# A change to a kernel

A Trainium2 kernel in raw Bass for eight cores. Each change is traced through the code before it is run; then its result is given, and at the end why.

## The inputs

From the reference program:

~~~python
D_MODEL = 1024
BATCH = 1
SEQ = 1024
DEPTH = 2
N_MIXERS = 4
HEAD_DIM = 64
N_HEADS = D_MODEL // HEAD_DIM
D_FF = 4 * D_MODEL
Q_BLOCK = 128
ROPE_THETA = 500000.0
ROT_DIM = HEAD_DIM // 4
RMS_EPS = 1e-6
NEG_INF = -1e30
FORCE_SCORE = 1e9
POOL_WINDOWS = (2, 4, 8, 16)
POOL_GROUP = D_MODEL // len(POOL_WINDOWS)
CONV_WIDTH = 3
NSA_KV_HEADS = 4
NSA_GROUP = N_HEADS // NSA_KV_HEADS
CMP_BLOCK = 32
CMP_STRIDE = 16
SLC_BLOCK = 64
SLC_TOPK = 16
WIN = 512
CMP_HIDDEN = 256
kernel_name = "hybrid_fox_pool_conv_nsa_trunk"
~~~

The reference program's inputs, by name, type and shape, before any split over the cores:

~~~text
x: float32 [1, 1024, 1024]
positions: int32 [1024]
l0_norm_mix: float32 [1024]
l0_fox_w_qkv: float32 [1024, 3072]
l0_fox_w_f: float32 [1024, 16]
l0_fox_b_f: float32 [16]
l0_fox_w_o: float32 [1024, 1024]
l0_norm_mlp: float32 [1024]
l0_mlp_w1: float32 [1024, 4096]
l0_mlp_w2: float32 [4096, 1024]
l1_norm_mix: float32 [1024]
l1_pool_w: float32 [4, 256, 256]
l1_pool_scale: float32 [1024]
l1_norm_mlp: float32 [1024]
l1_mlp_w1: float32 [1024, 4096]
l1_mlp_w2: float32 [4096, 1024]
l2_norm_mix: float32 [1024]
l2_conv_w_in: float32 [1024, 3072]
l2_conv_w: float32 [3, 1024]
l2_conv_w_out: float32 [1024, 1024]
l2_norm_mlp: float32 [1024]
l2_mlp_w1: float32 [1024, 4096]
l2_mlp_w2: float32 [4096, 1024]
l3_norm_mix: float32 [1024]
l3_nsa_w_in: float32 [1024, 2608]
l3_nsa_cmp_pe_k: float32 [32, 64]
l3_nsa_cmp_w1_k: float32 [2048, 256]
l3_nsa_cmp_w2_k: float32 [256, 64]
l3_nsa_cmp_pe_v: float32 [32, 64]
l3_nsa_cmp_w1_v: float32 [2048, 256]
l3_nsa_cmp_w2_v: float32 [256, 64]
l3_nsa_w_o: float32 [1024, 1024]
l3_norm_mlp: float32 [1024]
l3_mlp_w1: float32 [1024, 4096]
l3_mlp_w2: float32 [4096, 1024]
final_norm: float32 [1024]
~~~

## The kernel

This version passes the check below. Parts that the changes do not touch are left out, as marked.

~~~python
from contextlib import ExitStack
import numpy as np
import concourse.bass as bass
from concourse import mybir
F32 = mybir.dt.float32
F32R = mybir.dt.float32r
ACT = mybir.ActivationFunctionType
ALU = mybir.AluOpType
CORES = 8
T = 1024
D = 1024
P = 128
KD = D // P
HEADS = 16
HD = 64
PAIRS = HEADS // 2
FF = 4096
NF = FF // P
WINDOWS = (2, 4, 8, 16)
HALO = max(WINDOWS)
OWN = T // CORES
QN = OWN + HALO
Q2 = 2 * QN
FIRST_Q = T - QN
NT = T // P
HALF = 512
VQ = 256
VG = VQ + HEADS
V0_ORDER = (4, 5, 6, 7, 0, 1, 2, 3)
X_PIECES = [(0, HALF, HALF + 2 * P), (0, HALF + 2 * P, T), (0, 0, HALF)] + [(k, 0, T) for k in range(1, KD)]
FIRST_PIECES = len(X_PIECES) - KD + 1
SCALE = HD ** -0.5
EPS = 1e-6
NEG = -1e30
KB = 1024
ARENA = 206 * KB
RING_A, RING_B = 4, 16
SQ_BUFS = 3
STAT_BEHIND = 0
SPLIT_AHEAD = 14
STAT_AT = 14
O_EARLY = 2
O_AHEAD = 5
O_LAST = 4
GROUP = HALF // P
STACK = (slice(0, HALO), slice(32, 32 + HALO), slice(64, 64 + HALO))
STACKED = STACK[2].stop
GROUPS = NF // GROUP
FIRST_GROUPS = 3
KPAIRS = KD // 2
POOL_AT = 6
POOL_EARLY = 1
POOL_BEFORE_STAT = 2
WINDOWS_AHEAD = 4
FIRST_LIMIT = 8
FIRST_AHEAD = 2
UP1_AHEAD = 15
TAIL_AHEAD = 8
def unit_order():
    order = [("k", 0), ("q", 0)]
    for p in range(PAIRS - 1):
        order += [("q", p + 1), ("k", p + 1)]
        if p in (2, 4):
            order += [("v", p // 2, 0), ("v", p // 2, 1)]
    order += [("v", 3, 0), ("v", 3, 1)]
    order += [("o", j) for j in range(KD)]
    order += [("up0", f) for f in range(NF)]
    for j in range(KD):
        order += [("dn0", j, part) for part in range(NF // KD)]
        if j == POOL_AT:
            order.append(("pool", 0))
    order.append(("pool", 1))
    order += [("up1", c, kk) for kk in range(KPAIRS) for c in range(FIRST_GROUPS)]
# ... lines 74 to 79 left out
UNITS = unit_order()
U = {name: n for n, name in enumerate(UNITS)}
FIRST_B = U["o", 0]
UP1_ORDER = [name for name in UNITS if name[0] == "up1"]
def build(nc, weights, w_vg, x_t, x_own, b_f, gains, pool_scale, key_cols, mask, tri_in, ident_in, band_in, band_halo_in,
          gain_out, out):
    ctx = ExitStack()
    with ctx:
        def sem(name):
            return ctx.enter_context(nc.semaphore(name))
        base = (nc.sbuf_base + 31) // 32 * 32
        ctx.enter_context(nc.sbuf_tensor("arena", [P, ARENA // 4], F32))
        def at(name, shape, dt, off):
            return nc.alloc_sbuf_tensor_at(name, shape, dt, offset=base + off)
        ident = at("ident", [P, P], F32, 0)
        ident_r = at("ident_r", [P, P], F32R, 512)
        ones = at("ones", [P, P], F32, 1024)
# ... lines 97 to 100 left out
        band = at("window_band", [P, len(WINDOWS) * OWN], F32, 4512)
# ... lines 102 to 109 left out
        GT = NT * HEADS
# ... lines 111 to 114 left out
        XG = 16 * KB
        xg = at("x_gain_parts", [P, 2 * KD * T], F32R, XG)
        VK = 80 * KB
# ... lines 118 to 123 left out
        RA = 112 * KB
        LP = 144 * KB
        x_stage = [at(f"x_stage{k}", [P, T], F32, LP + 4 * KB * k) for k in range(KD)]
        vg_raw = at("w_vg_raw", [P, KD * VG], F32, RA)
        vg_lo = at("w_vg_lo", [P, KD * VG], F32R, RA)
        vg_hi = at("w_vg_hi", [P, KD * VG], F32R, RA + 4 * KD * VG)
        mask_f32 = at("mask_f32", [P, 2 * Q2], F32, LP + 33 * KB)
        logit = [at(f"logit{i}", [P, NT * Q2], F32, LP + 9216 * i) for i in range(2)]
        p_lo = [at(f"p_lo{i}", [P, NT * Q2], F32R, LP + 9216 * i) for i in range(2)]
        p_hi = [at(f"p_hi{i}", [P, NT * Q2], F32R, LP + 18432 + 9216 * i) for i in range(2)]
        max_tmp = [at(f"max_tmp{i}", [P, NT * Q2 // 2], F32, LP + 18432 + 9216 * i) for i in range(2)]
        OT = 180 * KB
        o_t = at("attn_out_parts", [P, PAIRS * Q2], F32R, OT)
        HT = 189 * KB
        q_hi = [at(f"q_hi{i}", [P, Q2], F32R, HT + 1152 * i) for i in range(2)]
        q_lo = [at(f"q_lo{i}", [P, Q2], F32R, HT + 2304 + 1152 * i) for i in range(2)]
        SC = HT + 4608
        sum_tmp = at("sum_tmp", [P, NT * Q2 // 2], F32, SC)
        max_all = at("max_all", [P, Q2], F32, SC + 4608)
        rstd_row = at("rstd_row", [P, QN], F32, SC + 5760)
        sum_own = at("sum_own", [P, QN], F32, SC + 6912)
        row_inv = at("row_inv", [P, QN], F32, SC + 7488)
        o_f32 = at("attn_out_f32", [P, QN], F32, SC + 8064)
        q_half = at("q_half", [P, QN], F32, SC + 8640)
        q_f32 = at("q_f32", [P, QN], F32, SC + 9216)
        diag = at("rstd_diagonals", [P, 2 * P], F32, SC)
        h_t = at("h_parts", [P, KD * Q2], F32R, HT)
        g_t = at("pool_in_parts", [P, KD * Q2], F32R, OT)
        hid = at("hidden_parts", [P, NF * Q2], F32R, LP)
        z_hi, z_lo = (at(n, [P, D], F32R, HT + 4 * KB * i) for i, n in enumerate(("pool_z_hi", "pool_z_lo")))
        m_t = at("mlp1_in_parts", [P, KD * 2 * OWN], F32R, LP)
        band_hi, band_lo = (at(n, [P, len(WINDOWS) * OWN], F32R, LP + 8 * KB + 2 * KB * i) for i, n in enumerate(
            ("window_band_hi", "window_band_lo")))
        band_stack = at("window_band_halo_parts", [STACKED, len(WINDOWS) * HALO], F32R, LP + 12 * KB)
        hid1 = [at(f"hidden_parts_1_{i}", [P, GROUP * 2 * OWN], F32R, LP + 18 * KB + 4 * KB * i) for i in range(3)]
        gain_row = at("gain_row", [P, D], F32, LP + 32 * KB)
        hid_nat = [at(f"hidden_nat{i}", [P, HALF], F32, OT + 2 * KB * i) for i in range(3)]
        x_nat = at("x_nat", [P, D], F32, HT)
        y_nat = at("y_nat", [P, D], F32, HT + 4 * KB)
        S2 = 198 * KB
        half_sb = [at(f"half_sb{i}", [P, 2 * QN], F32, S2 + 1152 * i) for i in range(2)]
        act_sb = [at(f"act_sb{i}", [P, 2 * QN], F32, S2 + 2304 + 1152 * i) for i in range(3)]
        both_sb = at("down_halves", [P, 2 * QN], F32, S2)
        z_stack = [at(f"pool_z_halo_parts{g}", [STACKED, 2 * P], F32R, off) for g, off in enumerate(
            (S2 + 1152, S2 + 3200, S2 + 6400, 1536))]
        y_sq = at("y_squares", [P, HALF], F32, S2)
        st_row = at("rstd_own_row", [P, QN], F32, S2 + 5760)
        st_ms = at("own_mean_square", [P, QN], F32, 1536)
        def ring_slot(n, off):
            return (at(f"w_raw{n}", [P, 1024], F32, off), at(f"w_lo{n}", [P, 1024], F32R, off),
                    at(f"w_hi{n}", [P, 1024], F32R, off + 4 * KB))
# ... lines 175 to 179 left out
        slot_q0 = ring_slot("q0", LP + 18432)
        def slot_of(u):
            if u == 1:
                return slot_q0
            return ring_a[(u + RING_A - 1) % RING_A] if u < FIRST_B else ring_b[(u - FIRST_B) % RING_B]
        ps = ctx.enter_context(nc.psum_tensor("acc", [P, 8 * HALF], F32))
        def bank(b, n=HALF):
            return ps[:, b * HALF:b * HALF + n]
        ident_s, mask_s, gains_s, bf_s, tri_s = (sem(n) for n in ("ident_in", "mask_in", "gains_in", "bf_in", "tri_in"))
        keys_s, pscale_s, band_s, band_halo_s, xr_s, gout_s = (sem(n) for n in (
            "keys_in", "pscale_in", "band_in", "band_halo_in", "residual_in", "gain_row_in"))
        x_in = [sem(f"x_in{i}") for i in range(len(X_PIECES))]
        vg_in = [sem(f"w_vg_in{i}") for i in range(KD)]
        vg_hi_done, vg_lo_done = sem("w_vg_hi"), sem("w_vg_lo")
        w_in_a = [sem(f"w_in_a{i}") for i in range(RING_A)]
        w_in_b = [sem(f"w_in_b{i}") for i in range(RING_B)]
        w_hi, w_lo, dn0_used, up1_used, dn1_used = (sem(n) for n in ("w_hi", "w_lo", "dn0_used", "up1_used", "dn1_used"))
        consts_ready, q_zeroed, e_zeroed = sem("consts_ready"), sem("q_zeroed"), sem("e_zeroed")
        xg_hi, xg_lo, sq_done, sq_added = sem("xg_hi"), sem("xg_lo"), sem("sq_done"), sem("sq_added")
        stat_full, ms_done, rt_done, newton, rstd_done = (sem(n) for n in ("stat_full", "ms_done", "rt_done", "newton",
                                                                            "rstd_done"))
        diag_done, row_full, row_done = sem("diag_done"), sem("row_full"), sem("row_done")
        gate_step, gate_act = sem("gate_step"), sem("gate_act")
        col_full, ncol_done = sem("col_full"), sem("ncol_done")
        proj_full = sem("proj_full")
        v_hi_done, v_lo_done = sem("v_hi_done"), sem("v_lo_done")
        scale_done, k_hi_done, k_lo_done = sem("scale_done"), sem("k_hi_done"), sem("k_lo_done")
        q_half_done, q_step, q_hi_done, q_lo_done = (sem(n) for n in ("q_half_done", "q_step", "q_hi_done", "q_lo_done"))
        s_full, s_used = sem("s_full"), sem("s_used")
        max_step, max_done, sub_done, exp_done = sem("max_step"), sem("max_done"), sem("sub_done"), sem("exp_done")
        p_hi_done, p_lo_done = sem("p_hi_done"), sem("p_lo_done")
        sum_step, sum_full, sum_packed, inv_done = sem("sum_step"), sem("sum_full"), sem("sum_packed"), sem("inv_done")
        pv_full, o_done, o_hi_done, o_lo_done = sem("pv_full"), sem("o_done"), sem("o_hi_done"), sem("o_lo_done")
        o_full, dn0_full, z_full = sem("o_full"), sem("dn0_full"), sem("z_full")
        x1_step, x2_step, x3_done = sem("x1_step"), sem("x2_step"), sem("x3_done")
        h_hi, h_lo, g_hi, g_lo, m_hi, m_lo = (sem(n) for n in ("h_hi", "h_lo", "g_hi", "g_lo", "m_hi", "m_lo"))
        sq1_step, sq2_done, sq2_added, sq3_done = (sem(n) for n in ("sq1_step", "sq2_done", "sq2_added", "sq3_done"))
# ... lines 217 to 221 left out
        z_hi_done, z_lo_done, z_twice_done, band_hi_done, band_lo_done, pooled = (sem(n) for n in (
            "z_hi_done", "z_lo_done", "z_twice_done", "band_hi_done", "band_lo_done", "pooled"))
# ... lines 224 to 235 left out
        PROJ = {name: n for n, name in enumerate(proj)}
        K1_BANK, COL_BANK = 3, 7
        LATER_V_BANKS = (4, 5, 0, 1, 2, 3, 4, 5)
        V_PAIR = {1: 2, 2: 4, 3: PAIRS - 1}
# ... lines 240 to 247 left out
        def proj_bank(n):
            return proj_banks[n]
        PV_BANKS = [6] * (PAIRS - 1) + [4]
        O_BANKS, DN0_BANKS = tuple(range(KD)), (6, 7)
        O_STAT_BANK, DN0_STAT_BANKS, POOL_STAT_BANK = 7, (4, 5), 5
        def z_psum(g):
            return bank(g)[:, 0:2 * P], bank(g)[0:HALO, 2 * P:4 * P]
        def pooled_psum(j):
            return bank(4 + j % 4, P)
        BAND_HALVES = [slice(i * 2 * OWN, (i + 1) * 2 * OWN) for i in range(2)]
        SS = VG + 16
        def xr_cols(j, first=0):
            return slice(j * QN + first, (j + 1) * QN)
        def tokens3(a, n, j0, j1, c0, c1):
            return a[:, :].rearrange("p (k n) -> p k n", n=n)[:, j0:j1, c0:c1]
        def up_banks(i):
            v = ps[:, 2 * (i % 3) * HALF:(2 * (i % 3) + 2) * HALF].rearrange("p (b n) -> p b n", n=HALF)
            return v[:, :, 0:QN], v[:, :, QN:Q2]
# ... lines 266 to 303 left out
        LIMIT = split_limits()
        @block.sync
        def _(sp):
            def load_unit(u):
                if u < FIRST_B:
                    if u >= RING_A:
                        sp.wait_ge(*used(u - RING_A))
                    elif u == 1:
                        sp.wait_ge(sq_done, KD - 1)
                        sp.wait_ge(xg_lo, FIRST_PIECES + KD - 2)
                    elif u:
                        sp.wait_ge(proj_full, NT)
                    s = w_in_a[(u + RING_A - 1) % RING_A]
                else:
                    b = u - FIRST_B
                    if b < 2:
                        sp.wait_ge(*used(u - RING_A))
                    elif b == 2:
                        sp.wait_ge(row_done, 1)
                    elif b == 3:
                        sp.wait_ge(s_full, NT * PAIRS)
                    elif b < RING_B - 2:
                        sp.wait_ge(proj_full, len(proj))
                    elif b < RING_B:
                        sp.wait_ge(pv_full, PAIRS)
                    else:
                        sp.wait_ge(*used(u - RING_B))
                    s = w_in_b[b % RING_B]
                sp.dma_start(slot_of(u)[0][:, :], weights[u]).then_inc(s, 16)
            for n, (k, c0, c1) in enumerate(X_PIECES):
                sp.dma_start(x_stage[k][:, c0:c1], x_t[k][:, c0:c1]).then_inc(x_in[n], 16)
                if k:
                    c = slice(k * VG, (k + 1) * VG)
                    sp.dma_start(vg_raw[:, c], w_vg[k]).then_inc(vg_in[k], 16)
            load_unit(0)
            sp.dma_start(ident[:, :], ident_in).then_inc(ident_s, 16)
            sp.dma_start(mask_f32[:, :], mask).then_inc(mask_s, 16)
            sp.dma_start(bf_sb[:, :], b_f.to_broadcast([P, HEADS])).then_inc(bf_s, 16)
            sp.dma_start(keys_sb[:, :], key_cols).then_inc(keys_s, 16)
            sp.dma_start(tri[:, :], tri_in).then_inc(tri_s, 16)
            sp.dma_start(pscale_sb[:, :], pool_scale).then_inc(pscale_s, 16)
            sp.dma_start(band[:, :], band_in).then_inc(band_s, 16)
            sp.dma_start(band_halo[:, :], band_halo_in).then_inc(band_halo_s, 16)
            for u in range(1, RING_A):
                load_unit(u)
            for u in range(RING_A, len(UNITS)):
                load_unit(u)
                if u == RING_A + 1:
                    sp.wait_ge(ncol_done, 1)
                    sp.dma_start(xr[:, :], x_own).then_inc(xr_s, 16)
                if u == U["up1", FIRST_GROUPS, 0]:
                    sp.wait_ge(dn0_full, KD)
                    sp.dma_start(gain_row[:, :], gain_out.to_broadcast([P, D])).then_inc(gout_s, 16)
            for i in range(2):
                sp.wait_ge(y_done[i], 1)
                sp.dma_start(out[:, i * HALF:(i + 1) * HALF], y_nat[:, i * HALF:(i + 1) * HALF]).then_inc(y_out[i], 16)
            for i in range(2):
                sp.wait_ge(y_out[i], 16)
        @block.gpsimd
        def _(gp):
            gp.memset(ones[:, :], 1.0).then_inc(consts_ready, 1)
            for i in range(2):
                gp.memset(q_hi[i][:, :].bitcast(F32), 0.0).then_inc(q_zeroed, 1)
                gp.memset(q_lo[i][:, :].bitcast(F32), 0.0).then_inc(q_zeroed, 1)
            gp.memset(gate_e[:, 0:HEADS], 0.0).then_inc(e_zeroed, 1)
            for p in range(PAIRS):
                gp.wait_ge(max_step, 3 * p + 3)
                gp.partition_all_reduce(max_all[:, :], max_tmp[p % 2][:, 0:Q2], P, bass.bass_isa.ReduceOp.max).then_inc(max_done, 1)
            n = KD * QN
            gp.wait_ge(x1_step, 2 * KD)
            gp.wait_ge(up_full, 4)
            gp.tensor_tensor(sq_r[:, :], xr[:, :], xr[:, :], ALU.mult).then_inc(sq1_step, 1)
            for step in range(3):
                n //= 2
                gp.wait_ge(sq1_step, step + 1)
                gp.tensor_tensor(sq_r[:, 0:n], sq_r[:, 0:n], sq_r[:, n:2 * n], ALU.add).then_inc(sq1_step, 1)
            gp.wait_ge(hid_lo, NF // 2)
            gp.wait_ge(inv1_step, 2)
            for g in range(len(WINDOWS)):
                gp.memset(z_stack[g][:, :].bitcast(F32), 0.0).then_inc(stacks_zeroed, 1)
            for j in range(1, KD - 1):
                if j == 1:
                    gp.wait_ge(sq2_done, 1)
                else:
                    gp.wait_ge(sq2_added, j - 1)
                gp.wait_ge(sq2_done, j + 1)
                gp.tensor_tensor(sq_r[:, 0:QN], sq_r[:, 0:QN], sq_r[:, j * QN:(j + 1) * QN], ALU.add).then_inc(sq2_added, 1)
            gp.wait_ge(dn0_full, KD)
            gp.memset(band_stack[:, :].bitcast(F32), 0.0).then_inc(stacks_zeroed, 1)
        def split_wait(eng, u):
            if u < FIRST_B:
                eng.wait_ge(w_in_a[(u + RING_A - 1) % RING_A], 16 * (u // RING_A + 1))
            else:
                b = u - FIRST_B
                eng.wait_ge(w_in_b[b % RING_B], 16 * (b // RING_B + 1))
        @block.scalar
        def _(act):
            split_at = [0]
            def split_until(n):
                for u in range(split_at[0], min(n, len(UNITS))):
                    raw, _, hi = slot_of(u)
                    split_wait(act, u)
                    act.activation(hi[:, :], raw[:, :], ACT.Copy).then_inc(w_hi, 1)
                    split_at[0] = u + 1
            def root(i, n, ms, rt):
                act.wait_ge(ms_done, i + 1)
                act.activation(rt[:, 0:n], ms[:, 0:n], ACT.Sqrt).then_inc(rt_done, 1)
            def v_part(q, t):
                n = PROJ["v", q, t]
                act.wait_ge(proj_full, n + 1)
                if q == 0:
                    act.wait_ge(gate_step, 1 if t >= 4 else 2)
                elif t == 0:
                    act.wait_ge(pv_full, 2 * q)
                act.activation(v_hi[:, t * VQ:(t + 1) * VQ], bank(proj_bank(n), VQ), ACT.Copy,
                               scale=rstd_col[:, t:t + 1]).then_inc(v_hi_done, 1)
            def k_part(p, c):
                n = PROJ["k", p, c]
                act.wait_ge(proj_full, n + 1)
                act.activation(k_hi[:, c * HALF:(c + 1) * HALF], bank(proj_bank(n)), ACT.Copy).then_inc(k_hi_done, 1)
            def q_halves(p):
                n = PROJ["q", p]
                act.wait_ge(proj_full, n + 1)
                if p:
                    act.wait_ge(q_step, 2 * p - 1)
                act.activation(q_half[:, :], ps[:, proj_bank(n) * HALF + QN:proj_bank(n) * HALF + Q2], ACT.Copy).then_inc(q_half_done, 1)
            def q_high(p):
                act.wait_ge(q_step, 2 * p + 2)
                if p == 0:
                    act.wait_ge(q_zeroed, 4)
                for half in range(2):
                    r = slice(half * HD, (half + 1) * HD)
                    act.activation(q_hi[p % 2][r, half * QN:(half + 1) * QN], q_f32[r, :], ACT.Copy).then_inc(q_hi_done, 1)
            act.dma_start(gain_sb[:, :], gains).then_inc(gains_s, 16)
            act.dma_start(vg_raw[:, 0:VG], w_vg[0]).then_inc(vg_in[0], 16)
            act.wait_ge(consts_ready, 1)
            act.activation(fin[:, 6:7], ones[:, 0:1], ACT.Sqrt).then_inc(consts_ready, 1)
            act.wait_ge(gains_s, 16)
            for n, (k, c0, c1) in enumerate(X_PIECES):
                act.wait_ge(x_in[n], 16)
                act.activation(xg[:, k * T + c0:k * T + c1], x_stage[k][:, c0:c1], ACT.Copy, scale=gain_sb[:, k:k + 1]).then_inc(xg_hi, 1)
                if n == 0 or k:
                    c = slice(k * VG, (k + 1) * VG)
                    act.wait_ge(vg_in[k], 16)
                    act.activation(vg_hi[:, c], vg_raw[:, c], ACT.Copy).then_inc(vg_hi_done, 1)
                if n < FIRST_PIECES - 1:
                    continue
# ... lines 451 to 476 left out
            def logits(p, t):
                s = NT * p + t
                act.wait_ge(s_full, s + 1)
                for half in range(2):
                    c0 = (s % 4) * HALF + half * QN
                    act.activation(logit[p % 2][:, t * Q2 + half * QN:t * Q2 + (half + 1) * QN], ps[:, c0:c0 + QN], ACT.Identity,
                                   bias=ncol[:, t * HEADS + 2 * p + half:t * HEADS + 2 * p + half + 1],
                                   scale=key_scale[:, t:t + 1]).then_inc(s_used, 1)
            def pack_sums(pair):
                act.wait_ge(sum_full, pair + 1)
                if pair:
                    act.wait_ge(inv_done, pair)
                for half in range(2):
                    r = slice(half * HD, (half + 1) * HD)
                    act.activation(sum_own[r, :], bank(7)[r, half * QN:(half + 1) * QN], ACT.Copy).then_inc(sum_packed, 1)
            def attn_out(pair):
                act.wait_ge(o_done, 2 * pair + 2)
                act.activation(o_t[:, pair * Q2:pair * Q2 + QN], o_f32[:, :], ACT.Copy).then_inc(o_hi_done, 1)
            def probs(p, h):
                act.wait_ge(sub_done, 2 * p + h + 1)
                c = slice(h * NT * Q2 // 2, (h + 1) * NT * Q2 // 2)
                act.activation(logit[p % 2][:, c], logit[p % 2][:, c], ACT.Exp).then_inc(exp_done, 1)
            def prob_part(p, h):
                c = slice(h * NT * Q2 // 2, (h + 1) * NT * Q2 // 2)
                act.wait_ge(exp_done, 2 * p + h + 1)
                act.activation(p_hi[p % 2][:, c], logit[p % 2][:, c], ACT.Copy).then_inc(p_hi_done, 1)
# ... lines 503 to 512 left out
            q_halves(1)
            act.activation(fin[:, 6:7], ones[:, 0:1], ACT.Exp).then_inc(consts_ready, 1)
            q_high(1)
            split_until(7)
# ... lines 517 to 578 left out
            def hid_part(i):
                act.wait_ge(up_sq, i + 1)
                act.activation(tokens3(hid, Q2, 2 * i, 2 * i + 2, 0, QN), act_sb[i % 3][:, :].rearrange("p (b n) -> p b n", n=QN),
                               ACT.Copy).then_inc(hid_hi, 1)
            act.activation(fin[:, 6:7], ones[:, 0:1], ACT.Sqrt).then_inc(consts_ready, 1)
            for i in range(NF // 2):
                a = act_sb[i % 3]
# ... lines 586 to 598 left out
            def z_part(g):
                act.wait_ge(z_full, g + 1)
                act.wait_ge(stacks_zeroed, len(WINDOWS))
                own, halo = z_psum(g)
                act.activation(z_stack[g][STACK[0], :], halo, ACT.Copy).then_inc(z_hi_done, 1)
                act.activation(z_hi[:, g * 2 * P:(g + 1) * 2 * P], own, ACT.Copy).then_inc(z_hi_done, 1)
                act.wait_ge(z_hi_done, 2 * g + 1)
                act.activation(z_stack[g][STACK[2], :], z_stack[g][STACK[0], :].bitcast(F32), ACT.Copy).then_inc(z_twice_done, 1)
# ... lines 607 to 618 left out
            act.wait_ge(rstd_done, 2)
            act.wait_ge(band_s, 16)
            act.wait_ge(band_halo_s, 16)
            for c in BAND_HALVES:
                act.activation(band_hi[:, c], band[:, c], ACT.Copy, scale=pool_rstd[:, 0:1]).then_inc(band_hi_done, 1)
                if c.start == 0:
                    act.wait_ge(stacks_zeroed, len(WINDOWS) + 1)
# ... lines 626 to 636 left out
            for b in range(2):
                act.wait_ge(nat_full, b + 1)
                act.activation(x_nat[:, b * HALF:(b + 1) * HALF], bank(4 + b), ACT.Copy).then_inc(nat_done, 1)
            def positive(c):
                act.wait_ge(up1_used, UP1_ORDER.index(("up1", c, KPAIRS - 1)) + 1)
                if c >= 3:
                    act.wait_ge(turned, c - 2)
                act.activation(hid_nat[c % 3][:, :], bank(c % 4), ACT.Relu).then_inc(relu1, 1)
                act.wait_ge(relu1, c + 1)
                act.activation(hid_nat[c % 3][:, :], hid_nat[c % 3][:, :], ACT.Square).then_inc(sq1, 1)
            def hid1_part(c):
                act.wait_ge(turned, c + 1)
                if c >= 3:
                    act.wait_ge(dn1_used, GROUP * (c - 2))
                act.activation(tokens3(hid1[c % 3], 2 * OWN, 0, GROUP, 0, OWN), bank(4 + c % 2).rearrange("p (i n) -> p i n", n=OWN),
                               ACT.Copy).then_inc(hid1_hi, 1)
# ... lines 653 to 662 left out
            for b in range(2):
                act.wait_ge(y_sum, b + 1)
                act.activation(y_sq[:, :], y_nat[:, b * HALF:(b + 1) * HALF], ACT.Square, accum_out=fin[:, b:b + 1]).then_inc(ss_done, 1)
                if b == 0:
                    act.wait_ge(ss_done, 1)
# ... lines 668 to 670 left out
            act.wait_ge(y_gain, 1)
            act.activation(y_nat[:, 0:HALF], y_nat[:, 0:HALF], ACT.Copy, scale=fin[:, 6:7]).then_inc(y_done[0], 1)
        @block.vector
        def _(dve):
            split_at = [0]
            def split_until(n):
                for u in range(split_at[0], min(n, len(UNITS))):
                    raw, lo, hi = slot_of(u)
                    dve.wait_ge(w_hi, u + 1)
                    dve.tensor_tensor(lo[:, :], raw[:, :], hi[:, :].bitcast(F32), ALU.subtract).then_inc(w_lo, 1)
                    split_at[0] = u + 1
            def rstd(i, full, src, n, ms, rt, r0, nw, dst):
                dve.wait_ge(*full)
                dve.tensor_scalar(ms[:, 0:n], src, 1.0 / D, EPS, ALU.mult, ALU.add).then_inc(ms_done, 1)
                dve.wait_ge(rt_done, i + 1)
                dve.reciprocal(r0[:, 0:n], rt[:, 0:n]).then_inc(newton, 1)
# ... lines 687 to 694 left out
            def v_part(q, t):
                dve.wait_ge(v_hi_done, NT * q + (V0_ORDER.index(t) if q == 0 else t) + 1)
                c = slice(t * VQ, (t + 1) * VQ)
                dve.scalar_tensor_tensor(v_lo[:, c], bank(proj_bank(PROJ["v", q, t]), VQ), rstd_col[:, t:t + 1],
                                         v_hi[:, c].bitcast(F32), ALU.mult, ALU.subtract).then_inc(v_lo_done, 1)
            def k_part(p, c):
                dve.wait_ge(k_hi_done, 2 * p + c + 1)
                cols = slice(c * HALF, (c + 1) * HALF)
                dve.tensor_tensor(k_lo[:, cols], bank(proj_bank(PROJ["k", p, c])), k_hi[:, cols].bitcast(F32),
                                  ALU.subtract).then_inc(k_lo_done, 1)
            def q_scaled(p):
                dve.wait_ge(q_half_done, p + 1)
                dve.tensor_tensor(q_f32[:, :], bank(proj_bank(PROJ["q", p]), QN), q_half[:, :], ALU.add).then_inc(q_step, 1)
                dve.wait_ge(q_step, 2 * p + 1)
                if p == 0:
                    dve.wait_ge(row_done, 1)
                dve.tensor_tensor(q_f32[:, :], q_f32[:, :], rstd_row[:, :], ALU.mult).then_inc(q_step, 1)
            def q_low(p):
                for half in range(2):
                    r, c = slice(half * HD, (half + 1) * HD), slice(half * QN, (half + 1) * QN)
                    dve.wait_ge(q_hi_done, 2 * p + half + 1)
                    dve.tensor_tensor(q_lo[p % 2][r, c], q_f32[r, :], q_hi[p % 2][r, c].bitcast(F32), ALU.subtract).then_inc(q_lo_done, 1)
            def squares_sum(k):
                if k >= 2:
                    dve.wait_ge(sq_added, k - 1)
                dve.wait_ge(sq_done, k + 1)
                dve.tensor_tensor(sq_sum[:, :], (sq_x[0] if k == 1 else sq_sum)[:, :], sq_x[k % SQ_BUFS][:, :], ALU.add).then_inc(sq_added, 1)
            for n, (k, c0, c1) in enumerate(X_PIECES):
                dve.wait_ge(xg_hi, n + 1)
                dve.scalar_tensor_tensor(xg[:, (KD + k) * T + c0:(KD + k) * T + c1], x_stage[k][:, c0:c1], gain_sb[:, k:k + 1],
                                         xg[:, k * T + c0:k * T + c1].bitcast(F32), ALU.mult, ALU.subtract).then_inc(xg_lo, 1)
                if n == 0 or k:
                    c = slice(k * VG, (k + 1) * VG)
                    dve.wait_ge(vg_hi_done, k + 1)
                    dve.tensor_tensor(vg_lo[:, c], vg_raw[:, c], vg_hi[:, c].bitcast(F32), ALU.subtract).then_inc(vg_lo_done, 1)
                if k >= 2:
                    squares_sum(k - 1)
# ... lines 732 to 738 left out
            def gate_rows(t0, t1):
                dve.tensor_tensor(g3(gate_z)[:, t0:t1], ps[:, :].rearrange("p (t n) -> p t n", n=HALF)[:, t0:t1, VQ:VG],
                                  rstd_col[:, t0:t1].unsqueeze(2).broadcast_to([P, t1 - t0, HEADS]), ALU.mult).then_inc(gate_step, 1)
# ... lines 742 to 781 left out
            def inverse_sums(p):
                dve.wait_ge(sum_packed, 2 * p + 2)
                dve.reciprocal(row_inv[:, :], sum_own[:, :]).then_inc(inv_done, 1)
            def attn_out(p):
                dve.wait_ge(inv_done, p + 1)
                dve.wait_ge(pv_full, p + 1)
                if p:
                    dve.wait_ge(o_lo_done, p)
                for half in range(2):
                    r, c = slice(half * HD, (half + 1) * HD), slice(half * QN, (half + 1) * QN)
                    dve.tensor_tensor(o_f32[r, :], bank(PV_BANKS[p])[r, c], row_inv[r, :], ALU.mult).then_inc(o_done, 1)
            def attn_part(p):
                dve.wait_ge(o_hi_done, p + 1)
                dve.tensor_tensor(o_t[:, p * Q2 + QN:(p + 1) * Q2], o_f32[:, :], o_t[:, p * Q2:p * Q2 + QN].bitcast(F32),
                                  ALU.subtract).then_inc(o_lo_done, 1)
            def maximum(p):
                n = NT * Q2
                dve.wait_ge(s_used, 2 * NT * (p + 1))
                for step in range(3):
                    n //= 2
                    if step:
                        dve.wait_ge(max_step, 3 * p + step)
                    a = logit[p % 2] if step == 0 else max_tmp[p % 2]
                    dve.tensor_tensor(max_tmp[p % 2][:, 0:n], a[:, 0:n], a[:, n:2 * n], ALU.max).then_inc(max_step, 1)
            def shifted(p, h):
                dve.wait_ge(max_done, p + 1)
                v = logit[p % 2][:, :].rearrange("p (t n) -> p t n", n=Q2)[:, h * NT // 2:(h + 1) * NT // 2, :]
                dve.tensor_tensor(v, v, max_all[:, :].unsqueeze(1).broadcast_to([P, NT // 2, Q2]),
                                  ALU.subtract).then_inc(sub_done, 1)
            def sums(p):
                n = NT * Q2
                dve.wait_ge(exp_done, 2 * p + 2)
                if p:
                    dve.wait_ge(sum_full, p)
                for step in range(3):
                    n //= 2
                    if step:
                        dve.wait_ge(sum_step, 3 * p + step)
                    a = logit[p % 2] if step == 0 else sum_tmp
                    dve.tensor_tensor(sum_tmp[:, 0:n], a[:, 0:n], a[:, n:2 * n], ALU.add).then_inc(sum_step, 1)
            def prob_part(p, h):
                c = slice(h * NT * Q2 // 2, (h + 1) * NT * Q2 // 2)
                dve.wait_ge(p_hi_done, 2 * p + h + 1)
                dve.tensor_tensor(p_lo[p % 2][:, c], logit[p % 2][:, c], p_hi[p % 2][:, c].bitcast(F32), ALU.subtract).then_inc(p_lo_done, 1)
# ... lines 826 to 904 left out
            def hid_part(i):
                dve.wait_ge(hid_hi, i + 1)
                dve.tensor_tensor(tokens3(hid, Q2, 2 * i, 2 * i + 2, QN, Q2), act_sb[i % 3][:, :].rearrange("p (b n) -> p b n", n=QN),
                                  tokens3(hid, Q2, 2 * i, 2 * i + 2, 0, QN).bitcast(F32), ALU.subtract).then_inc(hid_lo, 1)
# ... lines 909 to 924 left out
            def z_part(g):
                own, halo = z_psum(g)
                c = slice(g * 2 * P, (g + 1) * 2 * P)
                dve.wait_ge(z_hi_done, 2 * g + 2)
                dve.tensor_tensor(z_lo[:, c], own, z_hi[:, c].bitcast(F32), ALU.subtract).then_inc(z_lo_done, 1)
                dve.tensor_tensor(z_stack[g][STACK[1], :], halo, z_stack[g][STACK[0], :].bitcast(F32), ALU.subtract).then_inc(z_lo_done, 1)
# ... lines 931 to 950 left out
            for i, c in enumerate(BAND_HALVES):
                dve.wait_ge(band_hi_done, 1 if i == 0 else 4)
                dve.scalar_tensor_tensor(band_lo[:, c], band[:, c], pool_rstd[:, 0:1], band_hi[:, c].bitcast(F32), ALU.mult,
                                         ALU.subtract).then_inc(band_lo_done, 1)
# ... lines 955 to 958 left out
            def m_part(j):
                dve.wait_ge(m_hi, j + 1)
                dve.scalar_tensor_tensor(m_t[:, j * 2 * OWN + OWN:(j + 1) * 2 * OWN], xr[:, xr_cols(j, HALO)],
                                         gain_sb[:, 3 * KD + j:3 * KD + j + 1], m_t[:, j * 2 * OWN:j * 2 * OWN + OWN].bitcast(F32),
                                         ALU.mult, ALU.subtract).then_inc(m_lo, 1)
# ... lines 964 to 974 left out
            def hid1_part(c):
                dve.wait_ge(hid1_hi, c + 1)
                h = hid1[c % 3]
                dve.tensor_tensor(tokens3(h, 2 * OWN, 0, GROUP, OWN, 2 * OWN), bank(4 + c % 2).rearrange("p (i n) -> p i n", n=OWN),
                                  tokens3(h, 2 * OWN, 0, GROUP, 0, OWN).bitcast(F32), ALU.subtract).then_inc(hid1_lo, 1)
# ... lines 980 to 1018 left out
        def _(pe):
            xg_hi_t = lambda k, c0, n: xg[:, k * T + c0:k * T + c0 + n]
            xg_lo_t = lambda k, c0, n: xg[:, (KD + k) * T + c0:(KD + k) * T + c0 + n]
            def bank_free(n):
# ... lines 1023 to 1031 left out
                name = proj[max(m for m in range(n) if proj_bank(m) == proj_bank(n))]
                pe.wait_ge(*{"v": lambda: (v_lo_done, NT * name[1] + (V0_ORDER.index(name[2]) if name[1] == 0 else name[2]) + 1),
                             "k": lambda: (k_lo_done, 2 * name[1] + name[2] + 1),
                             "q": lambda: (q_step, 2 * name[1] + 1)}[name[0]]())
# ... lines 1036 to 1050 left out
            def values(q, t):
                for k in range(KD):
                    value_step(q, t, k)
# ... lines 1054 to 1067 left out
            def keys(p, c):
                for k in range(KD):
                    key_step(p, c, k)
# ... lines 1071 to 1087 left out
            def sums(p):
                pe.wait_ge(sum_step, 3 * p + 3)
                if p:
                    pe.wait_ge(sum_packed, 2 * p)
                pe.matmul(bank(7, Q2), ones[:, :], sum_tmp[:, 0:Q2], start=True, stop=True).then_inc(sum_full, 1)
            def scores(p):
                pe.wait_ge(q_lo_done, 2 * p + 2)
                for t in range(NT):
# ... lines 1096 to 1113 left out
                    if p < PAIRS - 1:
                        key_step(p + 1, 0, t)
                    else:
                        for k in (t % 4 * 2, t % 4 * 2 + 1):
                            value_step(3, t // 4, k)
            def weighted_values(p):
                if PV_BANKS[p] in PV_BANKS[:p]:
                    pe.wait_ge(o_done, 2 * p)
                out_v = bank(PV_BANKS[p], Q2)
                for t in range(NT):
                    pe.wait_ge(v_lo_done, NT * (p // 2) + t + 1 if p > 1 else NT)
                    if t % 4 == 0:
                        pe.wait_ge(p_lo_done, 2 * p + t // 4 + 1)
                    v, q = slice(t * VQ + p % 2 * P, t * VQ + (p % 2 + 1) * P), slice(t * Q2, (t + 1) * Q2)
                    pe.matmul(out_v, v_hi[:, v], p_hi[p % 2][:, q], start=(t == 0), stop=False)
                    pe.matmul(out_v, v_lo[:, v], p_hi[p % 2][:, q], start=False, stop=False)
                    mm = pe.matmul(out_v, v_hi[:, v], p_lo[p % 2][:, q], start=False, stop=(t == NT - 1))
                mm.then_inc(pv_full, 1)
            def token_step(dst, w, lo, hi, src, k, first, last):
                wide = lambda: pe.matmul(dst[:, 0:Q2], hi[:, w], src[:, k * Q2:(k + 1) * Q2], start=first, stop=last)
                if first:
                    wide()
                mm = pe.matmul(dst[:, 0:QN], lo[:, w], src[:, k * Q2:k * Q2 + QN], start=False, stop=False)
                return mm if first else wide()
            pe.wait_ge(consts_ready, 1)
            for n, (_, c0, c1) in enumerate(X_PIECES[:FIRST_PIECES]):
                tiles = range(c0 // P, c1 // P)
                pe.wait_ge(vg_hi_done, 1)
                pe.wait_ge(xg_hi, n + 1)
                for t in tiles:
                    pe.matmul(bank(t, VG), xg_hi_t(0, t * P, P), vg_hi[:, 0:VG], start=True, stop=False)
                pe.wait_ge(xg_lo, n + 1)
                for t in tiles:
                    pe.matmul(bank(t, VG), xg_lo_t(0, t * P, P), vg_hi[:, 0:VG], start=False, stop=False)
                pe.wait_ge(vg_lo_done, 1)
                for t in tiles:
                    pe.matmul(bank(t, VG), xg_hi_t(0, t * P, P), vg_lo[:, 0:VG], start=False, stop=False)
            for k in range(1, KD):
                pe.wait_ge(vg_lo_done, k + 1)
                c = slice(k * VG, (k + 1) * VG)
                pe.wait_ge(xg_lo, FIRST_PIECES + k)
                for t in V0_ORDER:
                    pe.matmul(bank(t, VG), xg_hi_t(k, t * P, P), vg_hi[:, c], start=False, stop=False)
                    pe.matmul(bank(t, VG), xg_lo_t(k, t * P, P), vg_hi[:, c], start=False, stop=False)
                    mm = pe.matmul(bank(t, VG), xg_hi_t(k, t * P, P), vg_lo[:, c], start=False, stop=(k == KD - 1))
                    if k == KD - 1:
                        mm.then_inc(proj_full, 1)
                        if t == V0_ORDER[STAT_BEHIND]:
                            pe.wait_ge(sq_added, KD - 1)
                            for n in range(NT):
                                mm = pe.matmul(bank(V0_ORDER[0])[:, SS + n:SS + n + 1], sq_sum[:, n * P:(n + 1) * P], ones[:, 0:1],
                                               start=True, stop=True)
                            mm.then_inc(stat_full, 1)
            keys(0, 0)
            pe.wait_ge(diag_done, 1)
            pe.wait_ge(v_lo_done, V0_ORDER.index(6) + 1)
            pe.matmul(bank(6, 2 * P), ones[:, :], diag[:, :], start=True, stop=True).then_inc(row_full, 1)
            queries(0)
            keys(0, 1)
# ... lines 1173 to 1175 left out
            pe.matmul(bank(COL_BANK, GT), tri[:, :], gate_a[:, :], start=True, stop=False)
            pe.matmul(bank(COL_BANK, GT), ones[:, :], gate_e[:, :], start=False, stop=True).then_inc(col_full, 1)
            pe.wait_ge(consts_ready, 4)
            for p in range(PAIRS):
# ... lines 1180 to 1198 left out
            def attn_product(j, k):
                u = U["o", j]
                _, lo, hi = slot_of(u)
                if k == 0:
                    pe.wait_ge(w_lo, u + 1)
                if j == 0 or k == PAIRS - 1:
                    pe.wait_ge(o_lo_done, k + 1)
                mm = token_step(bank(O_BANKS[j]), slice(k * P, (k + 1) * P), lo, hi, o_t, k, k == 0, k == PAIRS - 1)
                if k == PAIRS - 1:
                    mm.then_inc(o_full, 1)
# ... lines 1209 to 1232 left out
            for f in range(2, NF):
                for k in range(KD):
                    up(f, k)
                if f == STAT_AT:
                    pe.wait_ge(sq1_step, 4)
                    pe.matmul(bank(O_STAT_BANK, QN), ones[:, :], sq_r[:, 0:QN], start=True, stop=True).then_inc(o_stat, 1)
            def pool_product(g):
                u = U["pool", g // 2]
# ... lines 1241 to 1253 left out
            def pool_windows(j):
                g = j // 2
                out_p = pooled_psum(j)
                halo_p = out_p[:, 0:HALO]
                own, halo = slice(g * OWN, (g + 1) * OWN), slice(g * HALO, (g + 1) * HALO)
                z, zh = slice(j * P, (j + 1) * P), slice(j % 2 * P, (j % 2 + 1) * P)
                pe.wait_ge(z_lo_done, 2 * g + 2)
                pe.wait_ge(z_twice_done, g + 1)
                pe.wait_ge(band_hi_done, 3)
                pe.wait_ge(band_lo_done, 2 if g < 2 else 3)
                if j >= 4:
                    pe.wait_ge(x3_done, j - 3)
                pe.matmul(out_p, z_hi[:, z], band_hi[:, own], start=True, stop=False)
                pe.matmul(halo_p, z_stack[g][:, zh], band_stack[:, halo], start=False, stop=False)
                pe.matmul(out_p, z_hi[:, z], band_lo[:, own], start=False, stop=False)
                pe.matmul(out_p, z_lo[:, z], band_hi[:, own], start=False, stop=True).then_inc(pooled, 1)
            pe.wait_ge(inv1_step, 1)
            for j in range(KD):
                if j >= 2:
                    pe.wait_ge(x2_step, 3 * (j - 2) + 1)
                for part in range(NF // KD):
# ... lines 1275 to 1277 left out
                    for kk in range(KD):
# ... lines 1279 to 1281 left out
                        mm = token_step(bank(DN0_BANKS[j % 2]), slice(kk * P, (kk + 1) * P), lo, hi, hid, k, k == 0, k == NF - 1)
                    mm.then_inc(*((dn0_used, 1) if part < NF // KD - 1 else (dn0_full, 1)))
                if j == POOL_AT:
                    for g in range(POOL_EARLY):
                        pool_product(g)
            def stat(first, last, start):
                for i, c in enumerate((HALO, 0)):
                    mm = pe.matmul(bank(DN0_STAT_BANKS[i], 1), sq_r[:, first + c:first + c + P], ones[:, 0:1], start=start, stop=last)
                mm.then_inc(dn0_stat, 1)
# ... lines 1291 to 1312 left out
            def turn(c):
                pe.wait_ge(sq1, c + 1)
                if c >= 2:
                    pe.wait_ge(hid1_lo, c - 1)
                else:
                    pe.wait_ge(nat_done, c + 1)
                if c == 1:
                    pe.wait_ge(inv3_step, 1)
                for i in range(GROUP):
                    mm = pe.transpose(bank(4 + c % 2)[:, i * P:(i + 1) * P], hid_nat[c % 3][:, i * P:(i + 1) * P], ident[:, :])
                mm.then_inc(turned, 1)
            def down(c):
                last = c == GROUPS - 1
                for n, (i, b) in enumerate([(i, b) for b in range(2) for i in range(GROUP)] if last else
                                           [(i, b) for i in range(GROUP) for b in range(2)]):
                    f = c * GROUP + i
                    u = U["dn1", f]
                    _, lo, hi = slot_of(u)
                    if n == 0:
                        pe.wait_ge(hid1_lo, c + 1)
                    if b == 0:
                        pe.wait_ge(w_lo, u + 1)
                    h_hi_t, h_lo_t = (hid1[c % 3][:, (2 * i + part) * OWN:(2 * i + part + 1) * OWN] for part in range(2))
                    cols = slice(b * HALF, (b + 1) * HALF)
                    pe.matmul(bank(6 + b), h_hi_t, hi[:, cols], start=(f == 0), stop=False)
                    pe.matmul(bank(6 + b), h_lo_t, hi[:, cols], start=False, stop=False)
                    mm = pe.matmul(bank(6 + b), h_hi_t, lo[:, cols], start=False, stop=(f == NF - 1))
                    if f == NF - 1:
                        mm.then_inc(dn_full, 1)
                    elif b and not last:
                        mm.then_inc(dn1_used, 1)
            for j in range(KD + WINDOWS_AHEAD):
                if j < KD:
                    pool_windows(j)
                if j >= WINDOWS_AHEAD:
                    k = j - WINDOWS_AHEAD
                    pe.wait_ge(m_lo, k + 1)
                    for c in range(FIRST_GROUPS):
                        if k == 0:
                            pe.wait_ge(z_lo_done, 2 * c + 2)
                        up_group(c, k)
            pe.wait_ge(rstd_done, 2)
            for j in range(KD):
                mm = pe.transpose(bank(4 + j // 4)[:, j % 4 * P:(j % 4 + 1) * P], xr[:, xr_cols(j, HALO)], ident[:, :])
                if j % 4 == 3:
                    mm.then_inc(nat_full, 1)
            for c in range(FIRST_GROUPS, GROUPS):
                for k in range(KD):
                    up_group(c, k)
                if c == FIRST_GROUPS:
                    pe.wait_ge(nat_done, 2)
                    pe.wait_ge(sq3_done, KD)
                    for k in range(KD):
                        mm = pe.matmul(bank(POOL_STAT_BANK, 1), sq_r[:, k * OWN:(k + 1) * OWN], ones[:, 0:1], start=(k == 0),
                                       stop=(k == KD - 1))
                    mm.then_inc(pool_stat, 1)
# ... lines 1369 to 1384 left out
    band = np.stack([np.where((s <= t) & (s > t - w), 1.0 / np.minimum(token + 1, w), 0) - (s == t) for w in WINDOWS], 1)
    band = (band * there[FIRST_Q:, None, None]).astype(np.float32)
# ... lines 1387 to 1390 left out
def weight_units(w_qkv, w_o, w1_0, w2_0, w_pool, w1_1, w2_1):
    def tiles(w, c0, n):
        return w.reshape(-1, P, w.shape[1])[:, :, c0:c0 + n].transpose(1, 0, 2).reshape(P, -1)
    cut = {
# ... lines 1395 to 1405 left out
def kernel(**inputs):
# ... lines 1407 to 1421 left out
    for core in range(CORES):
# ... lines 1423 to 1434 left out
    args = [nc.dram_tensor(f"in_{n}", cores[0][n].shape, F32, kind="ExternalInput").ap() for n in names]
    args.append(nc.dram_tensor("out", (OWN, D), F32, kind="ExternalOutput").ap())
# ... lines 1437 to 1440 left out
~~~

## The check

Each version is built for the chip and then run in the instruction-level simulator with its race detector on. The run must end, and the outputs must be finite and agree with the reference within bounds. A version can fail by a data race, a semaphore race, a deadlock, NaN or inf, wrong values, a read of memory that it has not written, or a refusal by the build. The simulator fills memory that was never written with NaN and refuses most reads of bytes that still belong to an earlier tile.

## Change 1, to the kernel above

~~~diff
--- before.py
+++ after.py
@@ -52,6 +52,7 @@
 POOL_EARLY = 1
 POOL_BEFORE_STAT = 2
 WINDOWS_AHEAD = 4
+IDLE_FIRST, IDLE_PIECE, IDLE_ROW, IDLE_POOL = 4, 1, 4, 2
 FIRST_LIMIT = 8
 FIRST_AHEAD = 2
 UP1_AHEAD = 15
@@ -147,6 +148,7 @@
         q_half = at("q_half", [P, QN], F32, SC + 8640)
         q_f32 = at("q_f32", [P, QN], F32, SC + 9216)
         diag = at("rstd_diagonals", [P, 2 * P], F32, SC)
+        idle_in = at("idle_operand", [P, HALF], F32, SC + 1024)
         h_t = at("h_parts", [P, KD * Q2], F32R, HT)
         g_t = at("pool_in_parts", [P, KD * Q2], F32R, OT)
         hid = at("hidden_parts", [P, NF * Q2], F32R, LP)
@@ -195,6 +197,7 @@
         w_in_b = [sem(f"w_in_b{i}") for i in range(RING_B)]
         w_hi, w_lo, dn0_used, up1_used, dn1_used = (sem(n) for n in ("w_hi", "w_lo", "dn0_used", "up1_used", "dn1_used"))
         consts_ready, q_zeroed, e_zeroed = sem("consts_ready"), sem("q_zeroed"), sem("e_zeroed")
+        idle_ready = sem("idle_ready")
         xg_hi, xg_lo, sq_done, sq_added = sem("xg_hi"), sem("xg_lo"), sem("sq_done"), sem("sq_added")
         stat_full, ms_done, rt_done, newton, rstd_done = (sem(n) for n in ("stat_full", "ms_done", "rt_done", "newton",
                                                                             "rstd_done"))
@@ -362,6 +365,7 @@
         @block.gpsimd
         def _(gp):
             gp.memset(ones[:, :], 1.0).then_inc(consts_ready, 1)
+            gp.memset(idle_in[:, :], 1.0).then_inc(idle_ready, 1)
             for i in range(2):
                 gp.memset(q_hi[i][:, :].bitcast(F32), 0.0).then_inc(q_zeroed, 1)
                 gp.memset(q_lo[i][:, :].bitcast(F32), 0.0).then_inc(q_zeroed, 1)
@@ -1135,19 +1139,33 @@
                     wide()
                 mm = pe.matmul(dst[:, 0:QN], lo[:, w], src[:, k * Q2:k * Q2 + QN], start=False, stop=False)
                 return mm if first else wide()
+            def idle(b, n, src):
+                for _ in range(n):
+                    pe.matmul(bank(b), ones[:, :], src[:, :], start=True, stop=True)
             pe.wait_ge(consts_ready, 1)
+            pe.wait_ge(idle_ready, 1)
+            idle(3, IDLE_FIRST, idle_in)
             for n, (_, c0, c1) in enumerate(X_PIECES[:FIRST_PIECES]):
-                tiles = range(c0 // P, c1 // P)
-                pe.wait_ge(vg_hi_done, 1)
-                pe.wait_ge(xg_hi, n + 1)
-                for t in tiles:
-                    pe.matmul(bank(t, VG), xg_hi_t(0, t * P, P), vg_hi[:, 0:VG], start=True, stop=False)
-                pe.wait_ge(xg_lo, n + 1)
-                for t in tiles:
-                    pe.matmul(bank(t, VG), xg_lo_t(0, t * P, P), vg_hi[:, 0:VG], start=False, stop=False)
-                pe.wait_ge(vg_lo_done, 1)
-                for t in tiles:
-                    pe.matmul(bank(t, VG), xg_hi_t(0, t * P, P), vg_lo[:, 0:VG], start=False, stop=False)
+                def first_row(tiles):
+                    pe.wait_ge(vg_hi_done, 1)
+                    pe.wait_ge(xg_hi, n + 1)
+                    for t in tiles:
+                        pe.matmul(bank(t, VG), xg_hi_t(0, t * P, P), vg_hi[:, 0:VG], start=True, stop=False)
+                    pe.wait_ge(xg_lo, n + 1)
+                    for t in tiles:
+                        pe.matmul(bank(t, VG), xg_lo_t(0, t * P, P), vg_hi[:, 0:VG], start=False, stop=False)
+                    pe.wait_ge(vg_lo_done, 1)
+                    for t in tiles:
+                        pe.matmul(bank(t, VG), xg_hi_t(0, t * P, P), vg_lo[:, 0:VG], start=False, stop=False)
+                if n == 1:
+                    first_row(range(c0 // P, c1 // P))
+                    idle(3, IDLE_PIECE, idle_in)
+                elif n == FIRST_PIECES - 1:
+                    first_row(range(c0 // P, c1 // P - 1))
+                    idle(3, IDLE_ROW, idle_in)
+                    first_row([c1 // P - 1])
+                else:
+                    first_row(range(c0 // P, c1 // P))
             for k in range(1, KD):
                 pe.wait_ge(vg_lo_done, k + 1)
                 c = slice(k * VG, (k + 1) * VG)
@@ -1342,8 +1360,13 @@
                     elif b and not last:
                         mm.then_inc(dn1_used, 1)
             for j in range(KD + WINDOWS_AHEAD):
+                if j == 0:
+                    pe.wait_ge(band_s, 16)
+                    idle(7, IDLE_POOL, band)
                 if j < KD:
                     pool_windows(j)
+                if j == WINDOWS_AHEAD:
+                    idle(0, IDLE_POOL, band)
                 if j >= WINDOWS_AHEAD:
                     k = j - WINDOWS_AHEAD
                     pe.wait_ge(m_lo, k + 1)
~~~

### Trace

1. The diff, in order.
 - Constants `IDLE_FIRST, IDLE_PIECE, IDLE_ROW, IDLE_POOL = 4, 1, 4, 2`.
 - New SBUF name `idle_in`, [128, 512] F32 at `SC + 1024`.
 - New semaphore `idle_ready`.
 - GpSimd: a memset of `idle_in` to 1.0, placed second on its queue.
 - PE: helper `idle(b, n, src)`, two waits, then 4 products into bank 3.
 - PE: the k = 0 row becomes `first_row(tiles)`, with idle products into bank 3 at n = 1 and inside n = 2.
 - PE, final pool loop: a wait on `band_s`, 2 products into bank 7 before `pool_windows(0)`, and 2 into bank 0 at j = 4. Both read `band`.

2. Legality of one idle product. `pe.matmul(bank(b), ones[:, :], src[:, :], start=True, stop=True)` has stationary [128,128] F32, moving [128,512] F32 and output 512 fp32 = 2048 bytes, exactly one bank. The statistic products already pair F32 `ones` with F32 data. `band` is [P, 4 * 128] = [128, 512] F32, the same shape. Both operands are in SBUF and the output is in PSUM. Nothing here is illegal.

3. Who writes the operands first? `ones` is written by the memset that raises `consts_ready` to 1. ACT adds to it only after waiting for 1, so PE's `wait_ge(consts_ready, 1)` can be met only by that memset. `idle_in` is written under its own name by `gp.memset(idle_in[:, :], 1.0).then_inc(idle_ready, 1)`, and PE waits for `idle_ready` 1. That semaphore has one increment and one wait. The memset waits on nothing, so it cannot hang. The later counts `q_zeroed` 4 and `consts_ready` 4 are unchanged.

4. Bytes of `idle_in`. HT = 193536 and SC = 198144, so it covers 199168 to 201216. `diag` covers 198144 to 199168 and ends where it begins. `q_lo[1]` ends at HT + 4608 = SC. `x_stage[7]` ends at 176 KB = 180224. `vg_hi` ends at 129 KB. `mask_f32` lies in 177 to 179.25 KB. `slot_q0` covers 162 to 170 KB. `max_all` starts at SC + 4608, and `rstd_row`, `q_half` and `q_f32` lie above that. The arena end, 206 KB = 210944, is not approached, and no space is added. The addresses of `sq_x`, `sq_sum`, the small tensors and ring A are left out, so their distance from this range cannot be shown.

5. Could a printed tensor on the same bytes be written while PE still reads `idle_in`? `sum_tmp` covers SC to SC + 4608. Its first write is DVE `sums(0)`, which waits for `exp_done` 2. That follows the logits, `s_full`, and score products that PE issues after all idle products. The Trainium skill states that matmuls start and complete in program order, so `s_full` implies that the idle reads are over. `h_t` and `z_hi`/`z_lo` at HT come later still. The overlap is ordered.

6. Pieces by hand. `X_PIECES` has 3 + 7 = 10 entries and `FIRST_PIECES` = 10 - 8 + 1 = 3.
 - n = 0: columns 512 to 768, tiles 4 and 5, the else branch.
 - n = 1: columns 768 to 1024, tiles 6 and 7, then one idle product into bank 3.
 - n = 2 (`FIRST_PIECES - 1`): columns 0 to 512. `range(0, 3)` gives tiles 0, 1, 2, then 4 idle products into bank 3, then `[3]`.
 All eight tiles get their three k = 0 products once. The waits for `vg_hi_done` 1, `xg_hi` n + 1, `xg_lo` n + 1 and `vg_lo_done` 1 are inside `first_row`, so none is lost. The closure reads the current `n` and is called within the same trip. The second call at n = 2 repeats waits already met.

7. Does an idle product destroy a partial sum in bank 3? Its `start=True` clears the bits of the whole bank, and the data of all 512 columns is overwritten. Tile 3 is the only projection in bank 3, and its first product comes after the last idle there, with `start=True` over 272 columns. All idle products at banks 3 therefore precede the group. The squares' statistic uses bank `V0_ORDER[0]` = 4. ACT and DVE read bank 3 only after `proj_full`. Columns 272 to 511 keep 128.0, which is finite, and the printed readers stop at VG. No sum is lost.

8. Bank 7 before `pool_windows(0)`. Its last group is `DN0_BANKS[7 % 2]` = 7 for j = 7. Has its reader finished? The first `pool_windows` waits, such as `band_hi_done`, come after the idle and do not help. The statistic over `sq_r` does. `band_hi` depends on `rstd_done` 2, which depends on that statistic, so PE must issue it before this loop, in the left-out lines after `def stat`. The squares of tile 7 need the second residual of tile 7, which consumes bank 7. The precise wait beside the last `stat` is not printed, but a correct statistic over all eight tiles requires it.

9. What follows in bank 7? `pooled_psum(3)` is bank 7 and is first written at j = 3 with `start=True` over 128 columns. The halo product with `start=False` writes columns 0 to 15, inside those, so it adds to the right sum. The 2048 bytes left by idle are harmless. The z products use banks 0 to 3 and the statistic uses 4 and 5, so no open group is in bank 7.

10. Bank 0 at j = 4. It last held `z_psum(0)`: 256 own columns and 256 halo columns. DVE's `z_part(0)` reads it last and raises `z_lo_done` to 2, after waiting for `z_hi_done` 2, which covers both ACT reads. PE's `pool_windows(0)` already waited for `z_lo_done` 2, and `pool_windows(4)` for 6. So no reader is in flight, and the missing fresh wait in front of the idle is not needed. `up_group(0, 0)` comes afterwards in the same bank (`bank(c % 4)` as `positive` reads it). The body of `up_group` is left out. It already took over a bank full of z with its bits set, so it had to begin with `start=True`, and idle leaves the same kind of state.

11. `band` as operand. `sp.dma_start(band...)` raises `band_s` to 16 once, and PE waits for 16. The DMA is issued early and depends on nothing that PE does in the pool loop. ACT and DVE only read `band`. Its bytes are 4512 to 6560. `z_stack[3]` at 1536 ends at 2560 and `st_ms` at 2112, so neither touches it. `ones` ends at 1536. A further tensor over `band` is not visible in the print.

12. Weighing. Waits, counts, shapes and bank hand-overs hold on the printed lines. The riskiest new access is the idle write to bank 7. It is closed by the tile-7 statistic that must precede the loop, since `act.wait_ge(rstd_done, 2)` gates the band. Next is the `idle_in` range, which clears every printed early tensor but cannot be compared with the unprinted square buffers; a data race there is the main remaining way to fail. The forecast is that the version passes.

Verdict before the run: it passes the check (chance of passing: 87 in 100).

### Result

The version passed the check.

## Why change 1 passed

A near version failed with a data race:

~~~text
PsumBankConflict: PSUM bank conflict (core 0): DVE READ(acc) and the earlier PE WRITE(acc) both use PSUM bank 7, partitions 0-31, and nothing orders them: the earlier instruction is PE instruction #2939 and engine DVE is only synchronized with PE instructions through #2931.
Prior Instruction I-6345 :  PE Matmult out=[dt.float32@acc_set+3840:[[4096, 128], [1, 256]]] in=[dt.float32@window_band_56_set+256:[[512, 128], [1, 256]], dt.float32@ones_51_set:[[128, 128], [1, 128]]] start_tensor_calc=True stop_tensor_calc=True tile_size=(128, 128) tile_position=(0, 0) 
[cut]
~~~

From that version to this one:

~~~diff
--- before.py
+++ after.py
@@ -1140,7 +1140,7 @@
                 mm = pe.matmul(dst[:, 0:QN], lo[:, w], src[:, k * Q2:k * Q2 + QN], start=False, stop=False)
                 return mm if first else wide()
-            def idle(b, n, src, c0=0):
+            def idle(b, n, src):
                 for _ in range(n):
-                    pe.matmul(ps[:, b * HALF + c0:(b + 1) * HALF], ones[:, :], src[:, c0:HALF], start=True, stop=True)
+                    pe.matmul(bank(b), ones[:, :], src[:, :], start=True, stop=True)
             pe.wait_ge(consts_ready, 1)
             pe.wait_ge(idle_ready, 1)
@@ -1367,5 +1367,5 @@
                     pool_windows(j)
                 if j == WINDOWS_AHEAD:
-                    idle(7, IDLE_POOL * 2, band, HALF // 2)
+                    idle(0, IDLE_POOL, band)
                 if j >= WINDOWS_AHEAD:
                     k = j - WINDOWS_AHEAD
~~~

The easiest place to break is the filler at `if j == WINDOWS_AHEAD`, between `pool_windows(4)` and `up_group`. `idle(0, IDLE_POOL, band)` writes bank 0. Its printed earlier user is `z_psum(0)`. DVE raises `z_lo_done` to 2 after its two reads, having waited for `z_hi_done` 2, which follows both ACT reads. `pool_windows(0)` already held PE at `pe.wait_ge(z_lo_done, 2 * g + 2)`, which is 2.

The near version wrote columns 256 to 511 of bank 7 there (`acc_set+3840`, 256 wide). By `pooled_psum(j)`, `bank(4 + j % 4, P)`, bank 7 holds the pooled tile of j = 3. At j = 4 PE has waited only for `x3_done` 1, so tile 3's reader is not known to be done. The message says DVE is synchronized through #2931 and the conflicting write is #2939. Four window products and four idles make exactly 8, so #2931 is likely the last product of `pool_windows(3)`, and the read the one of its result.

The narrower columns did not help. The message pairs accesses by bank and partitions 0-31. The Trainium skill's PSUM page agrees: different addresses in one bank and quadrant still collide on the chip. Bank 0 has no such pending reader.

The trace in hindsight. The forecast was right. Step 10 decided it, with step 9 placing tile 3 in bank 7, the bank the near version hit. Step 7 holds false words. Step 7: "Tile 3 is the only projection in bank 3". The code has `K1_BANK, COL_BANK = 3, 7`, and `LATER_V_BANKS` contains 3; tile 3 is the only user of bank 3 in the first value pass. Its words "the printed readers stop at VG" (272) also hold only for that first pass: `logits` reads bank 3 up to column 287, after score products. The later users come after the early idles, so the conclusion stands. Step 8 inferred the tile-7 wait from left-out lines, and step 10 inferred the start of `up_group`. Step 4 left open the unprinted square buffers and ring A. The pass settles for the checker that no race or wrong value arises from these. It says nothing about the chip.

To carry over. When filler products are added between real ones on PE, check that the last ACT or DVE reader of the whole target bank is already waited for. Choosing unused columns of a bank in use is no protection.
